# A change to a kernel

A Trainium2 kernel in Tile. Each change is traced through the code before it is run; then its result is given, and at the end why.

## The inputs

From the reference program:

~~~python
D_MODEL = 1024
BATCH = 1
SEQ = 256
DEPTH = 1
HG_HEADS = 4
HG_HEAD_K = 128
HG_HEAD_V = 128
HG_KEY = HG_HEADS * HG_HEAD_K
HG_VAL = HG_HEADS * HG_HEAD_V
GLA_HEADS = 4
GLA_HEAD_K = 64
GLA_HEAD_V = 128
GLA_KEY = GLA_HEADS * GLA_HEAD_K
GLA_VAL = GLA_HEADS * GLA_HEAD_V
GLA_GATE_RANK = 16
GLA_GATE_NORMALIZER = 16.0
MIX_WIDTH = HG_VAL + GLA_VAL
IN_SPLITS = (HG_KEY, HG_KEY, HG_VAL, HG_VAL, GLA_KEY, GLA_KEY, GLA_VAL, GLA_GATE_RANK, GLA_VAL)
IN_WIDTH = sum(IN_SPLITS)
CHUNK = 64
PEER_HEADS = 8
PEER_N_KEYS = 128
PEER_N_EXPERTS = PEER_N_KEYS * PEER_N_KEYS
PEER_QUERY_DIM = 256
PEER_HALF = PEER_QUERY_DIM // 2
PEER_TOPK = 16
PEER_BLOCK = 128
EPS = 1e-6
N_BRANCH = 4
BRANCH_W = D_MODEL // 2
DN_HEADS = 4
DN_DK = BRANCH_W // DN_HEADS
DN_DV = BRANCH_W // DN_HEADS
DN_CHUNK = 64
CONV_W = 4
GM_GROUPS = 4
GM_CH = BRANCH_W // GM_GROUPS
GM_CHUNK = 128
SW_HEADS = 8
SW_KV_HEADS = 2
SW_HD = BRANCH_W // SW_HEADS
SW_WINDOW = 128
SW_BLOCK = 128
MEM_LEN = 256
def setup_inputs(seed=0):
    out = dict(first_inputs(seed))
    for name, value in second_inputs(seed + 1).items():
        if name != "x":
            out[name + "_2"] = value
    return out
def setup_inputs(seed=0):
    import zlib
    import numpy as np
    out = dict(_drawn_inputs(seed))
    spreads = {}
    factors = {'hg_lower_logits': 4.292,
     'hg_norm_g': 3.03,
     'gla_norm_g': 2.877,
     'norm_mem_2': 6.334,
     'sinks_2': 120.897,
     'dn_norm_2': 4.532,
     'gm_norm_2': 8.0,
     'spatial_b_2': 5.462,
     'norm2_g': 2.878}
    for name, (base, spread) in spreads.items():
        noise = np.random.default_rng([zlib.crc32(name.encode()), seed]).standard_normal(out[name].shape)
        drawn = base * np.exp(spread * noise) if base else spread * noise
        out[name] = __import__('jax').numpy.asarray(drawn.astype(out[name].dtype))
    for name, factor in factors.items():
        out[name] = (out[name] * factor).astype(out[name].dtype)
    return out
~~~

## The kernel

This version passes the check below. Parts that the changes do not touch are left out, as marked.

~~~python
from contextlib import ExitStack
import numpy as np
import concourse.bass as bass
import concourse.tile as tile
from concourse import mybir
from concourse._compat import with_exitstack
F32 = mybir.dt.float32
F32R = mybir.dt.float32r
BF = mybir.dt.bfloat16
I32 = mybir.dt.int32
U32 = mybir.dt.uint32
AF = mybir.ActivationFunctionType
OP = mybir.AluOpType
AX = mybir.AxisListType
PSUM = bass.MemoryType.PSUM
P = 128
T = 256
NB = T // P
D = 1024
# ... lines 20 to 28 stand in the diff
LEVELS = (1, 2, 4, 8, 16, 32, 64)
C_N1, C_NP, C_NM, C_BG, C_HG, C_CW, C_SB = 0, 8, 16, 24, 26, 34, 82
C_END = 86
# ... lines 32 to 41 stand in the diff
    live = list(gens)
    while live:
        for g in list(live):
            try:
                next(g)
            except StopIteration:
                live.remove(g)
def weave(main, fill, rate):
    due, more, i = 0.0, True, 0
    for waits in main:
        if waits is True:
            next(fill)
            yield
            continue
        due += rate(i) if callable(rate) else rate
        i += 1
        while more and due >= 1.0:
            due -= 1.0
            try:
                next(fill)
            except StopIteration:
                more = False
        yield
    yield from fill
def pace(main, step, fills, gap):
    now, wake = 0.0, {f: 0.0 for f in fills}
    def go(f):
        try:
            r = next(f)
# ... lines 71 to 83 left out
def until(d, *keys):
    for _ in range(10000):
        if all(k in d for k in keys):
            return
        yield True
    raise KeyError(keys)
def chain(*gens):
    for g in gens:
        yield from g
@with_exitstack
def kernel_body(ctx, tc, I, out, dbg=None):
    nc = tc.nc
    dbg = dbg or {}
# ... lines 97 to 102 stand in the diff
    def slot(name, dt=F32):
# ... lines 104 to 114 stand in the diff
        return t.rearrange("p (c n) -> p c n", c=2)
    def load_to(n, queue=nc.sync):
        while state["next"] < min(n, 4 * G_END):
            i = state["next"]
            raw[i] = slot(f"w{i}")
            queue.dma_start(out=raw[i], in_=I["wts"][4 * STREAM[i // 4] + i % 4])
            state["next"] += 1
    def cut(x, hi, lo, eng=None):
        S.copy(hi, x)
        (eng or V).tensor_tensor(out=lo, in0=x, in1=hi.bitcast(F32), op=OP.subtract)
# ... lines 125 to 131 stand in the diff
    def wt(g, c):
        i = 4 * g + c // 2
        load_to(i + 1 + state["depth"])
        cut_to(i + 1 + state["ahead"])
        return chunks(raw[i])[:, c % 2]
    def wt2(g, c):
        wt(g, c)
        return [p[:, c % 2] for p in parts[4 * g + c // 2]]
    xv = I["x"].rearrange("o (b p) d -> p (o b) d", p=P)
    xr = [slot(f"x{b}") for b in range(NB)]
    mats = cpool.tile([P, 4, P], F32, name="mats")
    ident, tri, low, up = [mats[:, i] for i in range(4)]
    chan = cpool.tile([P, C_END], F32, name="chan")
    lvl = cpool.tile([P, 7, P], F32, name="lvl")
    w_low = slot("w_low")
    w_glow, w_gup = w_low[:, :KC * 16].rearrange("p (c n) -> p c n", c=KC), w_low[:16, 512:768]
    rows = cpool.tile([P, R_END], F32, name="rows")
    nc.sync.dma_start(out=xr[0], in_=xv[:, 0])
    nc.sync.dma_start(out=mats, in_=I["mats"])
    nc.sync.dma_start(out=xr[1], in_=xv[:, 1])
    nc.sync.dma_start(out=chan, in_=I["chan"])
    load_to(4)
    nc.sync.dma_start(out=w_glow, in_=I["w_glow"].rearrange("p (c n) -> p c n", c=KC))
    nc.sync.dma_start(out=w_gup, in_=I["gla_w_gate_up"][0])
    load_to(6)
    nc.sync.dma_start(out=rows, in_=I["rows"][:, :R_END].to_broadcast([P, R_END]))
    load_to(8)
    nc.sync.dma_start(out=lvl, in_=I["lvl"])
    def row(i, name, queue=S):
        t = slot(name)
        queue.dma_start(out=t, in_=I["gains"][i:i + 1].to_broadcast([P, D]))
# ... lines 163 to 170 left out
    G.iota(iota16, pattern=[[1, 16]], base=0, channel_multiplier=0, allow_small_or_imprecise_dtypes=True)
    def bank(name, tag="pj"):
        return psum.tile([P, 512], F32, tag=tag, name=name)
    def bank4(name, tag="ps"):
        return bank(name, tag).rearrange("p (a b) -> p a b", b=P)
    def small(name, *shape, dt=F32, bufs=2):
        return work.tile([P, *shape], dt, tag=name, name=name, bufs=bufs)
    def rstd(ss, n, scale, name, eps=EPS):
        t = small(f"rsa{n}", n)
        V.tensor_scalar(t, ss, scale, eps, op0=OP.mult, op1=OP.add)
        r = small(f"rsb{n}", n)
        if state["pool"]:
            G.tensor_tensor(out=r, in0=t, in1=mhalf.to_broadcast([P, n]), op=OP.pow)
            return r
        ri, u = r.bitcast(I32), small(f"rsc{n}", n)
        V.tensor_single_scalar(ri, t.bitcast(I32), 1, op=OP.logical_shift_right)
        V.tensor_scalar(ri, ri, -1.0, float(0x5F3759DF), op0=OP.mult, op1=OP.add)
        for _ in range(3):
            V.scalar_tensor_tensor(u, r, -0.5, r, op0=OP.mult, op1=OP.mult)
            V.tensor_tensor(out=u, in0=u, in1=t, op=OP.mult)
            V.scalar_tensor_tensor(r, u, 1.5, r, op0=OP.add, op1=OP.mult)
        return r
    state["pool"] = True
    def row_rstd(x, width, name, junk=None):
        ss = small("ss", 1)
        j = slot(f"{name}_sq") if junk is None else junk
        S.activation(j[:, :width], x, AF.Square, accum_out=ss)
        return rstd(ss, 1, 1.0 / width, name)
    def rstd2(ss):
        t = small("rst2", 2)
        V.tensor_scalar(t[:, 0:1], ss[:, 0:1], ss[:, 1:2], EPS, op0=OP.add, op1=OP.add)
        G.tensor_tensor(out=t[:, 1:2], in0=t[:, 0:1], in1=mhalf, op=OP.pow)
        return t[:, 1:2]
    def halves_rstd(x, junk, adds, meanwhile=lambda: None):
        ss = small("ssh", 2)
        for nh in range(2):
            s = slice(nh * 512, (nh + 1) * 512)
            adds[nh](s)
            S.activation(junk[:, s], x[:, s], AF.Square, scale=D ** -0.5, accum_out=ss[:, nh:nh + 1])
# ... lines 210 to 212 left out
    def transposed(x, put, n=KC, scale=None):
        for h in range(n // 4):
            pt = bank4("pt")
            for c in range(4):
                cc = 4 * h + c
                if scale is None:
                    TE.transpose(pt[:, c], x[:, cc * P:(cc + 1) * P], ident)
                else:
                    TE.matmul(pt[:, c], x[:, cc * P:(cc + 1) * P], scale, start=True, stop=True)
            yield
            put(h, pt)
        yield
    def put_into(dst):
        def put(h, pt):
            o = dst[:, 4 * h:4 * h + 4]
            if h % 2:
                V.tensor_copy(o, pt)
            else:
                S.copy(o, pt)
        return put
    def gained(o, pt, gain, h):
        V.tensor_tensor(out=o, in0=pt, in1=gain[:, 4 * h:4 * h + 4, None].to_broadcast([P, 4, P]), op=OP.mult)
    def mm3(ps, first, second, start, stop):
        (fh, fl), (sh, sl) = first, second
        TE.matmul(ps, fh, sh, start=start, stop=False)
        TE.matmul(ps, fh, sl, start=False, stop=False)
        TE.matmul(ps, fl, sh, start=False, stop=stop)
    def proj_tok(g, xT, name, n=KC, c0=0, w0=0):
        ps = bank(name)
        for c in range(n):
            x = xT(c0 + c)
            if isinstance(x, tuple):
                mm3(ps, x, wt2(g, w0 + c), c == 0, c == n - 1)
            else:
                TE.matmul(ps, x, wt(g, w0 + c), start=c == 0, stop=c == n - 1)
            if c % 2:
                yield
        return ps
    def proj_chan(ps, g, cb, xT):
        s = slice(cb * P, (cb + 1) * P)
        for c in range(KC):
            x = xT(c)
            if isinstance(x, tuple):
                mm3(ps, [w[:, s] for w in wt2(g, c)], x, c == 0, c == KC - 1)
            else:
                TE.matmul(ps, wt(g, c)[:, s], x, start=c == 0, stop=c == KC - 1)
    def scaled(x, name):
        xs = slot(f"{name}_s")
# ... lines 261 to 273 stand in the diff
                for c in range(4):
                    S.activation(t[:, c], pt[:, c], AF.Copy, scale=chan[:, C_N1 + 4 * h + c:C_N1 + 4 * h + c + 1])
            cut(t, xh[h][:, :, tb], xl[h][:, :, tb])
        xs = scaled(xr[b], f"n1{b}")
        yield
        yield from transposed(xs, put)
    def xT_all(c):
        return xh[c // 4][:, c % 4], xl[c // 4][:, c % 4]
    def xT_of(b):
        def f(c):
            return tuple(t[c // 4][:, c % 4, b * P:(b + 1) * P] for t in (xh, xl))
        return f
# ... lines 286 to 288 left out
    gls_ = slot3("gls", 2 * KC, 16, F32R)
    gls = gls_[:, :KC], gls_[:, KC:]
    def bounds():
        V.tensor_tensor(out=lb[:, 0], in0=l0, in1=l1, op=OP.max)
        V.tensor_tensor(out=lb[:, 1], in0=l0, in1=lb[:, 0], op=OP.subtract)
        V.tensor_tensor(out=lb[:, 2], in0=l1, in1=lb[:, 0], op=OP.subtract)
        S.activation(lb[:, 1:3], lb[:, 1:3], AF.Exp)
        V.tensor_tensor(out=lb[:, 3], in0=lb[:, 1], in1=lb[:, 2], op=OP.add)
        V.reciprocal(lb[:, 4], lb[:, 3])
        V.tensor_tensor(out=fb, in0=lb[:, 2], in1=lb[:, 4], op=OP.mult)
        V.tensor_scalar(fb, fb, 0.5, None, op0=OP.mult)
        V.tensor_tensor(out=fa, in0=lb[:, 1], in1=lb[:, 4], op=OP.mult)
        V.tensor_tensor(out=fa, in0=fa, in1=fb, op=OP.add)
        V.tensor_scalar(nfb, fb, -1.0, None, op0=OP.mult)
        cut(w_glow, gls[0], gls[1])
    q1 = [slot3(f"q1{b}", 6) for b in range(NB)]
    k1 = [slot3(f"k1{b}", 6) for b in range(NB)]
    f1 = [slot3(f"f1{b}", 6) for b in range(NB)]
    v1 = [slot3(f"v1{b}", 8) for b in range(NB)]
    og = [slot3(f"og{b}", 8) for b in range(NB)]
    def chan_pair(g, hh, name):
        ps = bank(name)
        for j in range(2):
            proj_chan(ps[:, j * T:(j + 1) * T], g, 2 * hh + j, xT_all)
        return ps
    def by_block(ap, b):
        return ap.rearrange("p (j b t) -> p j b t", j=2, b=NB)[:, :, b]
    def front_chan():
        two = psum.tile([P, 2, 512], F32, tag="acc", bufs=1, name="hf")
        pss = [bank("hf"), bank("hf"), two[:, 0], two[:, 1]]
        for c in range(KC):
            for cb in range(4):
                mm3(pss[cb][:, :T], [w[:, cb * P:(cb + 1) * P] for w in wt2(G_IN, c)], xT_all(c), c == 0, c == KC - 1)
        for h in range(4):
            th = small("th", 512)[:, :T]
            S.activation(th, pss[h][:, :T], AF.Tanh, scale=0.5)
            for b in range(NB):
                t = th[:, b * P:(b + 1) * P]
# ... lines 327 to 333 stand in the diff
        glow = slot("glow")[:16, :T]
        V.tensor_copy(glow, ps[:16, :T])
        for hh in range(2):
            ps = chan_pair(G_IN + 1, hh, "hq")
            th = small("th", 512)
            S.activation(th, ps, AF.Tanh, scale=0.5)
            ph = slot("ph")[:, :512]
            S.activation(ph, ps, AF.Copy, scale=0.5)
            for b in range(NB):
                V.scalar_tensor_tensor(q1[b][:, 2 * hh:2 * hh + 2], by_block(th, b), 1.0, by_block(ph, b),
                                       op0=OP.add, op1=OP.mult)
            if hh == 0:
                pz = bank("gz")
                for j in range(2):
                    TE.matmul(pz[:, j * T:(j + 1) * T], w_gup[:, j * P:(j + 1) * P], glow, start=True, stop=True)
                za, zm = small("th", 512), slot("zm")[:, :512]
                for j in range(2):
                    bg = chan[:, C_BG + j:C_BG + j + 1]
                    s = slice(j * T, (j + 1) * T)
                    S.activation(za[:, s], pz[:, s], AF.Abs, bias=bg)
                    V.tensor_scalar(zm[:, s], pz[:, s], bg, 0.0, op0=OP.add, op1=OP.min)
                S.activation(za, za, AF.Exp, scale=-1.0)
                S.activation(za, za, AF.Ln, bias=one)
                V.tensor_tensor(out=zm, in0=zm, in1=za, op=OP.subtract)
                for b in range(NB):
                    S.activation(f1[b][:, 4:6], by_block(zm, b), AF.Exp, scale=1.0 / 16.0)
            yield
        ps = chan_pair(G_IN + 2, 0, "gq")
        for b in range(NB):
            S.activation(q1[b][:, 4:6], by_block(ps, b), AF.Copy, scale=64.0 ** -0.5)
        yield
        ps = chan_pair(G_IN + 2, 1, "gk")
        for b in range(NB):
            S.copy(k1[b][:, 4:6], by_block(ps, b))
        yield
    def gate_tok(dst, ps, gain):
        th = small("th", 512)
        S.activation(th, ps, AF.Tanh, scale=0.5)
# ... lines 372 to 390 stand in the diff
        return (h, 0, P) if h < 4 else (4 + (h - 4) // 2, 64 * (h % 2), 64 * (h % 2) + 64)
    def halves(t, m):
        v = t.rearrange("p a (n two m) -> p a n two m", two=2, m=m)
        return v[:, :, :, 0], v[:, :, :, 1]
    mx = {}
    def mixer_levels(b, lag):
# ... lines 397 to 400 left out
        fill = G if b == 0 else V
# ... lines 402 to 404 left out
        todo = []
        def scores(level, kt, qt):
            m = LEVELS[level - 1] if level else 0
            for i0, hs in ((0, (0, 1, 2, 3)), (4, (4, 6)), (6, (5, 7))):
# ... lines 409 to 421 left out
                todo.append((level, o, mask, ps))
        def place():
            for level, o, m, ps in todo:
# ... lines 425 to 428 left out
            todo.clear()
        scores(0, k, q)
        yield
        for m in LEVELS:
            sh = [P, 6, P // (2 * m), m]
            (p0, p1), (s0, _) = halves(pfx, m), halves(sfx, m)
# ... lines 435 to 440 left out
            for _ in range(lag):
# ... lines 442 to 447 left out
        if b + 1 < NB:
# ... lines 449 to 453 left out
    def mixer_state(b):
        _, ql, kl = mx[b]
        for g0, g1 in ((0, 4), (4, 6)):
            pt = bank4("kst_p")
            for t in range(g0, g1):
                TE.transpose(pt[:, t - g0], kl[:, t], ident)
# ... lines 460 to 473 left out
    def mixer_out(b):
        sc, ql, _ = mx[b]
        mix = slot("mix")
        ss = small("ss8", 8)
        pos = []
        for g in range(2):
            po = bank4("o1")
            pos.append(po)
# ... lines 482 to 489 left out
        for g, po in enumerate(pos):
            sq = small("th", 512).rearrange("p (a b) -> p a b", a=4)
            S.activation(sq, po, AF.Square)
            V.tensor_reduce(out=ss[:, 4 * g:4 * g + 4], in_=sq, axis=AX.X, op=OP.add)
            if b == 0:
                rs.append(rstd(ss[:, 4 * g:4 * g + 4], 4, 1.0 / P, "on"))
                if g == 0:
                    V.tensor_tensor(out=mixes[g], in0=po, in1=og[b][:, 0:4], op=OP.mult)
# ... lines 498 to 500 left out
        for g, (m, r) in enumerate(zip(mixes, rs)):
            if b or g:
                V.tensor_tensor(out=m, in0=pos[g], in1=og[b][:, 4 * g:4 * g + 4], op=OP.mult)
# ... lines 504 to 507 left out
        def put(h, pt):
            cut(pt, *[t[:, 4 * h:4 * h + 4] for t in mixT])
        yield from transposed(mix, put_into(mixT) if b else put)
        for nh in range(2):
            ps = yield from proj_tok(G_OUT + nh, lambda c: mixT[:, c] if b else tuple(t[:, c] for t in mixT), "wo")
            o = xr[b][:, nh * 512:(nh + 1) * 512]
            V.tensor_tensor(out=o, in0=ps, in1=o, op=OP.add)
            if b == 0:
                if nh == 0:
# ... lines 517 to 523 stand in the diff
    gw = [cpool.tile([P, 8, 16], F32, name=f"gw{b}") for b in range(NB)]
    act = cpool.tile([P, 8, 16], F32, name="act")
    hn, hnT, rowt, score = {}, {}, {}, {}
    def load_keys():
        rowt["n2"] = row(0, "row_n2")
        sk = [slot3(f"skT{i}", 8) for i in range(2)]
        for i in range(2):
            S.dma_start(out=sk[i], in_=I["skT"][:, i * 1024:(i + 1) * 1024].rearrange("p (h n) -> p h n", h=8))
        rowt["sk"] = sk
    def peer_norm(b):
        if b:
            hn[b] = slot(f"hn{b}")
            r = row_rstd(xr[b], D, "n2", hn[b])
            V.scalar_tensor_tensor(hn[b], xr[b], r, rowt["n2"], op0=OP.mult, op1=OP.mult)
        else:
            r = rstd2(score["ss"])
            for s in (slice(0, 512), slice(512, D)):
                V.scalar_tensor_tensor(hn[b][:, s], xr[b][:, s], r, rowt["n2"][:, s], op0=OP.mult, op1=OP.mult)
        hnT[b] = slot3(f"hnT{b}", 8)
        yield
        yield from transposed(hn[b], put_into(hnT[b]))
    def top8(src, vals, idxs, i):
        o = slice(8 * i, 8 * i + 8)
        if i:
            V.match_replace(out=src, in_to_replace=vals[:, 0:8], in_values=src, imm_value=-3.0e38)
        V.max(out=vals[:, o], in_=src)
        V.max_index(idxs[:, o], vals[:, o], src)
    def peer_scores(b, h):
        if b and (b, h // 4) not in score:
            score[b, h // 4] = slot3(f"score{h // 4}", 8)
# ... lines 554 to 560 stand in the diff
        yield
        psc = bank4("psc")
        for j in range(2):
            k = 2 * h + j
            TE.matmul(psc[:, j], qT[:, j], rowt["sk"][k // 8][:, k % 8], start=True, stop=True)
        s = score[b, h // 4][:, 2 * (h % 4):2 * (h % 4) + 2] if b else small("sc2", 2, P)
# ... lines 567 to 569 left out
    def first_scores():
        ps = [bank("pq"), bank("pq")]
        qT = [small("qT", 2, P)[:, j] for j in range(2)]
        for j in range(2):
            proj_chan(ps[j][:, :P], G_Q, j, lambda c: hnT[0][:, c])
        psc = [bank("psc", "ps")[:, :P] for j in range(2)]
# ... lines 576 to 579 left out
    routed = {}
    def peer_select(b, h):
        yield from until(score, (b, "of", h))
        s = score[b, "of", h]
        tv, ti = small("tv", 2, 16), small("ti", 2, 16, dt=U32)
# ... lines 585 to 588 left out
        cand = small("cand", 16, 16, bufs=1)
        best, pos = small("best", 16), small("pos", 16, dt=U32)
        V.tensor_tensor(out=cand, in0=tv[:, 0, :, None].to_broadcast([P, 16, 16]),
                        in1=tv[:, 1, None, :].to_broadcast([P, 16, 16]), op=OP.add)
        flat = cand.rearrange("p a b -> p (a b)")
        tif = small("tif", 2, 16, dt=BF)
        def places(c0, c1):
            n, c = c1 - c0, slice(c0, c1)
            pa = small("pa", 2, 16, dt=U32)[:, :, :n]
            V.tensor_single_scalar(pa[:, 0], pos[:, c], 4, op=OP.logical_shift_right)
            V.tensor_single_scalar(pa[:, 1], pos[:, c], 15, op=OP.bitwise_and)
            paf = small("paf", 2, 16, dt=BF)[:, :, :n]
            V.tensor_copy(paf, pa)
            sel = small("sel", 2, 16)[:, :, :n]
            oh = small("oh", 2, 16, 16, bufs=1, dt=BF)[:, :, :n]
# ... lines 604 to 606 left out
            V.tensor_reduce(out=sel, in_=oh, axis=AX.X, op=OP.add)
            V.scalar_tensor_tensor(idx[b][:, h, c], sel[:, 0], 128.0, sel[:, 1], op0=OP.mult, op1=OP.add)
# ... lines 609 to 615 left out
        nm, es, ex = small("nm", 1), small("es", 1), small("ex", 16)
        S.activation(nm, best[:, 0:1], AF.Copy, scale=-1.0)
        S.activation(ex, best, AF.Exp, bias=nm, accum_out=es)
        places(8 if first else 0, 16)
        routed[b, h] = True
        yield
        V.reciprocal(es, es)
# ... lines 623 to 683 stand in the diff
            V.tensor_tensor(out=x[:, s], in0=x[:, s], in1=a.rearrange("p a n -> p (a n)")[:, s], op=OP.add)
        def scale(s):
            V.scalar_tensor_tensor(x[:, s], x[:, s], r, nf[:, s], op0=OP.mult, op1=OP.mult)
        r = halves_rstd(x, junk, (add, add))
        cut_to(4 * Z_GV + 1, G)
# ... lines 689 to 696 stand in the diff
        hh2[b] = slot3(f"hh{b}", 8, P, F32R), slot3(f"hl{b}", 8, P, F32R)
        def put(h, pt):
# ... lines 699 to 705 stand in the diff
        yield
        V.scalar_tensor_tensor(xr[b], xr[b], r, rowt["nf"], op0=OP.mult, op1=OP.mult)
        dump("x2", xr[b], lambda d: d[b * P:(b + 1) * P])
        yield
    mk, mv = {}, {}
    def memory():
        memT = []
        for b in range(NB):
            t = slot(f"mem{b}")
            S.dma_start(out=t, in_=I["mem"].rearrange("o (b p) d -> p (o b) d", p=P)[:, b])
            memT.append(slot3(f"memT{b}", 8))
            def put(h, pt):
                gained(memT[b][:, 4 * h:4 * h + 4], pt, chan[:, C_NM:C_NM + 8], h)
            ts = scaled(t, f"nm{b}")
            yield
            yield from transposed(ts, put)
        mk[0] = slot3("mk", 4, T)
        for b in range(NB):
            ps = bank("mk")
            for j in range(4):
                proj_chan(ps[:, j * P:(j + 1) * P], G_MEM, j, lambda c: memT[b][:, c])
# ... lines 727 to 729 left out
        for b in range(NB):
            ps = yield from proj_tok(G_MEM + 1, lambda c: memT[b][:, c], "mv")
# ... lines 732 to 735 left out
    def pre2(b):
        hT[b] = slot3(f"hT{b}", 8)
        def put(h, pt):
            s = slice(4 * h, 4 * h + 4)
            gained(hT[b][:, s], pt, chan[:, C_NP:C_NP + 8], h)
        xs = scaled(xr[b], f"np{b}")
        yield
        yield from transposed(xs, put)
    def pre2_cut(b):
        hh2[b] = slot3(f"hh{b}", 8, P, F32R), slot3(f"hl{b}", 8, P, F32R)
        cut(hT[b], *hh2[b])
# ... lines 747 to 751 left out
    def qkv(b):
        qkvT = []
        for g in range(3):
            ps = bank("qkv")
            for cb in range(4):
                proj_chan(ps[:, cb * P:(cb + 1) * P], G_QKV + b * AGAIN + g, cb, h_of(b))
                yield
            yield
            raw_ = slot("qkvr")[:, :4 * (P + 3)].rearrange("p (a b) -> p a b", a=4)
# ... lines 761 to 765 left out
            if b + 1 < NB:
# ... lines 767 to 769 left out
            for cb in range(4):
                cw = chan[:, C_CW + 4 * (4 * g + cb):C_CW + 4 * (4 * g + cb) + 4]
                S.activation(dst[:, cb], raw_[:, cb, 0:P], AF.Copy, scale=cw[:, 0:1])
                for tap in range(1, 4):
                    V.scalar_tensor_tensor(dst[:, cb], raw_[:, cb, tap:tap + P], cw[:, tap:tap + 1],
                                           dst[:, cb], op0=OP.mult, op1=OP.add)
                if cb % 2:
                    yield
            th = small("th", 512).rearrange("p (a b) -> p a b", b=P)
            S.activation(th, dst, AF.Tanh, scale=0.5)
            V.scalar_tensor_tensor(dst, th, 1.0, dst, op0=OP.add, op1=OP.mult)
            qkvT.append(dst)
            yield
        B2["qkvT", b] = qkvT
    def small_proj(b):
        ws = B2["w_small"]
        ps = bank("swk")
        for c in range(KC):
# ... lines 788 to 800 left out
        ps = bank(name)
# ... lines 802 to 826 left out
        V.tensor_tensor(out=z, in0=ba[:, 4:8], in1=rows[:, R_DT:R_DT + 4], op=OP.add)
        V.scalar_tensor_tensor(g, z, -1.0, z, op0=OP.mult, op1=OP.min)
        S.activation(g, g, AF.Exp)
        S.activation(g, g, AF.Ln, bias=one)
# ... lines 831 to 834 left out
        V.scalar_tensor_tensor(g, z, 0.0, g, op0=OP.max, op1=OP.add)
        V.scalar_tensor_tensor(g, g, -1.0, nea, op0=OP.mult, op1=OP.mult)
        V.tensor_scalar(beta, beta, 0.5, 0.5, op0=OP.mult, op1=OP.add)
        yield
        ps = bank4("gc")
# ... lines 840 to 846 left out
        V.tensor_tensor(out=ekd, in0=ps[:, 0, 4:8], in1=gc, op=OP.subtract)
        S.activation(egc, gc, AF.Exp)
        S.activation(ekd, ekd, AF.Exp)
        V.tensor_scalar(hb, beta, 0.5, None, op0=OP.mult)
# ... lines 851 to 856 left out
        S.activation(dL, dL, AF.Exp, scale=-1.0)
        yield
        V.scalar_tensor_tensor(nbe, beta, -1.0, egc, op0=OP.mult, op1=OP.mult)
        V.tensor_tensor(out=dT, in0=dT, in1=tri[:, None, :].to_broadcast([P, 4, P]), op=OP.mult)
        V.tensor_tensor(out=dL, in0=dL, in1=low[:, None, :].to_broadcast([P, 4, P]), op=OP.mult)
        return beta, egc, ekd, nbe, hb, dT, dL
    st = {}
    def deltanet(b):
# ... lines 865 to 867 left out
        X = slot3("X", 8)
# ... lines 869 to 871 left out
        ps = bank4("l2p")
# ... lines 873 to 897 left out
        pq = bank4("kq")
# ... lines 899 to 901 left out
        V.tensor_tensor(out=dT, in0=pq, in1=dT, op=OP.mult)
# ... lines 903 to 912 left out
        V.tensor_tensor(out=X[:, 4:8], in0=idb, in1=Lm, op=OP.subtract)
# ... lines 914 to 922 left out
        for i in range(2, 8):
# ... lines 924 to 934 left out
            lo, hi = [h_[:, 0:4] for h_ in halves(X, LEVELS[i - 1])][0], [h_[:, 4:8] for h_ in halves(X, LEVELS[i - 1])][1]
# ... lines 936 to 982 left out
        V.tensor_reduce(out=ss, in_=o[:, 4:8], axis=AX.X, op=OP.add)
# ... lines 984 to 1006 left out
    def branch_T(n, b, z=None):
# ... lines 1008 to 1010 left out
            V.tensor_tensor(out=y, in0=y, in1=B2[z, "of", b], op=OP.mult)
# ... lines 1012 to 1015 left out
        def put(h, pt):
            cut(pt, *parts_)
        yield from transposed(y, put, n=4)
# ... lines 1019 to 1035 left out
        ps = bank4("sp")
# ... lines 1037 to 1066 left out
        V.tensor_reduce(out=m, in_=sc, axis=AX.X, op=OP.max)
        V.scalar_tensor_tensor(m, m, sc_, sk, op0=OP.mult, op1=OP.max)
        V.tensor_scalar(nm, m, -1.0, None, op0=OP.mult)
        V.tensor_tensor(out=es, in0=sk, in1=m, op=OP.subtract)
# ... lines 1071 to 1076 left out
        V.tensor_tensor(out=su, in0=su, in1=es, op=OP.add)
# ... lines 1078 to 1102 left out
        V.tensor_tensor(out=y.rearrange("p (h d) -> p h d", h=8), in0=po.rearrange("p (h d) -> p h d", h=8),
                        in1=su[:, :, None].to_broadcast([P, 8, 64]), op=OP.mult)
        B2["y", UP_C, b] = y
        yield
    def memory_attn(b):
# ... lines 1108 to 1112 left out
        for hp in range(2):
# ... lines 1114 to 1123 left out
            for j in range(2):
                h = 2 * hp + j
                S.activation(s[:, j], ps[:, j], AF.Exp, scale=sc_, bias=m[:, h:h + 1], accum_out=su[:, h:h + 1])
            yield
            pt = bank4("mt")
            for j in range(4):
                TE.transpose(pt[:, j], s[:, j // 2, (j % 2) * P:(j % 2 + 1) * P], ident)
# ... lines 1131 to 1134 left out
        po = bank4("mo")
# ... lines 1136 to 1140 left out
        y = slot(f"ym{b}")[:, :512]
        V.tensor_tensor(out=y.rearrange("p (h d) -> p h d", h=4), in0=po,
                        in1=su[:, :, None].to_broadcast([P, 4, P]), op=OP.mult)
# ... lines 1144 to 1146 left out
    def gate_proj(n):
        for b in range(NB):
            gates[b, n] = slot(f"gate{b}{n}")
        for nh in range(2):
            for b in range(NB):
                ps = yield from proj_tok(G_GATE + 3 * n + nh, h2_of(b), "gate")
                S.activation(gates[b, n][:, nh * 512:(nh + 1) * 512], ps, AF.Tanh, scale=0.5)
                yield
    mg = {}
    def merge(n):
        order = [(nh, b) for nh in range(2) for b in range(NB)] if n < 3 else [
            (nh, b) for b in range(NB) for nh in range(2)]
        for nh, b in order:
            yield from until(yT, (b, n))
            ps = yield from proj_tok(G_GATE + 3 * n + 2, lambda c: (yT[b, n][0][:, c], yT[b, n][1][:, c]), "up", n=4, w0=4 * nh)
            s = slice(nh * 512, (nh + 1) * 512)
            gt = gates[b, n][:, s]
            if n == 0:
                if nh == 0:
                    mg[b] = slot(f"mg{b}")
                V.scalar_tensor_tensor(mg[b][:, s], gt, 1.0, ps, op0=OP.add, op1=OP.mult)
            else:
                V.scalar_tensor_tensor(gt, gt, 1.0, ps, op0=OP.add, op1=OP.mult)
                V.tensor_tensor(out=mg[b][:, s], in0=mg[b][:, s], in1=gt, op=OP.add)
            yield
    fin = {}
    def finish_T(b):
        fin[b] = slot3(f"mh{b}", 8, P, F32R), slot3(f"ml{b}", 8, P, F32R)
        def put(h, pt):
            hi, lo = [t[:, 4 * h:4 * h + 4] for t in fin[b]]
            S.activation(hi, pt, AF.Copy, scale=0.5)
            V.scalar_tensor_tensor(lo, pt, 0.5, hi.bitcast(F32), op0=OP.mult, op1=OP.subtract)
        yield from transposed(mg[b], put)
    def finish(b):
        mh, ml = fin[b]
        o = slot(f"o{b}")
        ss = small("ssh", 2)
        for nh in range(2):
            ps = yield from proj_tok(G_O2 + nh, lambda c: (mh[:, c], ml[:, c]), "o2")
            S.activation(small("th", 512), ps, AF.Square, scale=D ** -0.5, accum_out=ss[:, nh:nh + 1])
            if nh:
                r = rstd2(ss)
            s = slice(nh * 512, (nh + 1) * 512)
            V.tensor_tensor(out=o[:, s], in0=ps, in1=rowt["np"][:, s], op=OP.mult)
            yield
        for nh in range(2):
            s = slice(nh * 512, (nh + 1) * 512)
            V.scalar_tensor_tensor(o[:, s], o[:, s], r, xr[b][:, s], op0=OP.mult, op1=OP.add)
            nc.sync.dma_start(out=out[0][b * P:(b + 1) * P, s], in_=o[:, s])
        yield
    def both(f, *a, **k):
        for b in range(NB):
            yield from f(*a, b, **k)
    n0, n1 = norm1(0), norm1(1)
    for g, n in ((n0, 0), (n1, 0), (n0, 0), (n1, 1), (n0, 1), (n1, 2), (n0, 3), (n1, 4)):
        next(g, None)
        cut_to(n)
    run(n0, n1)
    bounds()
    state.update(ahead=3, share=3)
    run(front_chan())
# ... lines 1208 to 1235 stand in the diff
    def block2_consts():
        rowt["nf"] = row(1, "row_nf")
        wsm = [slot3(f"wsm{i}", 3, 264) for i in range(3)]
        for c in range(KC):
            S.dma_start(out=wsm[c // 3][:, c % 3], in_=I["w_small"][:, c * 264:(c + 1) * 264])
        B2["w_small"] = wsm
# ... lines 1242 to 1245 left out
        S.dma_start(out=swT, in_=I["swT"].rearrange("p (g t) -> p g t", g=4))
        V.tensor_tensor(out=swT, in0=swT, in1=tri[:, None, :].to_broadcast([P, 4, P]), op=OP.mult)
        B2["swT"] = swT
    def routes():
        for h in range(1, 8):
            if h == 4:
                state["scored"] = True
            yield from peer_scores(0, h)
            yield from peer_select(0, h)
# ... lines 1255 to 1261 stand in the diff
        for h in range(8):
            yield from until(score, (0, "of", h))
            yield from peer_scores(1, h)
        yield from step(block2_consts)
        state["depth"] = 4
        yield from memory()
        yield from until(routed, ("out", 0))
        yield from pre2(0)
        yield from small_proj(0)
        yield from qkv(0)
        yield from q_proj(G_SWQ, "swq", 0)
        yield from q_proj(G_XMQ, "xmq", 0)
        state["depth"] = 0
        yield from deltanet(0)
# ... lines 1276 to 1286 stand in the diff
        return 0.0 if state["left"] <= LAST else 1.0 if i < 14 else 0.3 if i < 75 else 0.5 if i < 500 else 1.0
    run(weave(weave(peer(), routes(), rate_routes), shadow(), rate_shadow))
    state["pool"] = True
    rowt["gm"] = slot("row_gm")[:, :512]
    state["share"] = SHARE
    state["ahead"] = -1
    lo, sp = last_out(1), chain(spatial_u(Z_GU, "gmu", [0]), spatial_u(Z_GV, "gmv", [0]))
    next(lo)
    for _ in range(4):
        next(sp)
    next(lo)
    for _ in range(2):
        next(sp)
    run(lo, sp)
    state.update(depth=4, ahead=3)
    run(spatial_u(Z_GU, "gmu", [1]))
    run(spatial_u(Z_GV, "gmv", [1]))
    def tail_main():
        yield from small_proj(1)
        yield from qkv(1)
        yield from q_proj(G_SWQ, "swq", 1)
        yield from q_proj(G_XMQ, "xmq", 1)
        yield from z_silu(Z_GZ, "zgm")
        yield from z_silu(Z_SW, "zsw")
        yield from z_silu(Z_XM, "zxm")
        yield from z_silu(Z_DN, "zdn", gain=rows[:, R_DN:R_DN + P])
# ... lines 1313 to 1317 left out
        for waits in merge(3):
            yield waits
            i += waits is not True
            if i > 6:
                next(turned, None)
# ... lines 1323 to 1325 left out
        yield from both(branch_T, UP_C, z="zsw")
        yield from memory_attn(1)
        yield from both(branch_T, UP_M, z="zxm")
# ... lines 1329 to 1333 left out
        yield from both(branch_T, UP_A, z="zdn")
    rowt["np"] = row(2, "row_np", nc.sync)
    nc.sync.dma_start(out=rowt["gm"], in_=I["rows"][:, R_GM:R_GM + 512].to_broadcast([P, 512]))
    pace(tail_main(), 1.4, (tail_delta(), tail_spatial(0), tail_spatial(1), tail_rest()), 2.2)
    run(finish(0), finish_T(1))
    run(finish(1))
def pack(inputs):
    a = {k: np.asarray(v) for k, v in inputs.items()}
    f = np.float32
    def tiles(w):
# ... lines 1344 to 1348 left out
    o = np.concatenate([[0], np.cumsum([512, 512, 512, 512, 256, 256, 512, 16, 512])])
    hq, hf, hi, hg, gq, gk, gv, gl, gg = [w[:, o[i]:o[i + 1]] for i in range(9)]
    o = np.concatenate([[0], np.cumsum([1536, 512, 4, 4, 1024, 512, 512, 128, 128, 512, 512, 512, 4096])])
    dq, dz, db, da, guv, gz, sq, sk, sv, sz, xq, xz, gt = [w2[:, o[i]:o[i + 1]] for i in range(13)]
    main = np.concatenate([hf, hq, gq, gk, hi, gv, hg, gg], 1)
    wq = a["peer_w_q"][0]
    sq = sq.reshape(D, 2, 4, 64).transpose(0, 2, 1, 3).reshape(D, 512)
    main2 = np.concatenate([dq, sq, xq, guv, gz, sz, xz, dz], 1)
    up = a["w_up_2"][0]
    wts = [tiles(main), tiles(a["w_out"][0]), tiles(wq), tiles(a["w_mem_kv_2"][0]), tiles(main2)]
    for n in (1, 2, 3, 0):
        wts += [tiles(gt[:, 1024 * n:1024 * (n + 1)]), tiles(up[n])]
    wts += [tiles(a["w_out_2"][0])]
    def kmajor(m):
        k, n = m.shape
        return np.ascontiguousarray(m.reshape(k // P, P, n).transpose(1, 0, 2).reshape(P, -1))
    def cols(v):
        return v.reshape(-1, P).T
    chan = np.concatenate([
# ... lines 1368 to 1371 left out
    rows = np.concatenate([a["hg_norm_g"][0], a["gla_norm_g"][0], a["dn_norm_2"][0], a["a_log_2"][0],
                           a["dt_bias_2"][0], a["sinks_2"][0], a["gm_norm_2"][0]])[None]
    gains = np.stack([a["norm2_g"][0], a["norm_f_g"], a["norm_post_2"][0]])
    i = np.arange(P)
    eye = np.eye(P, dtype=f)
    tri = (i[:, None] <= i[None, :]).astype(f)
    low = (i[:, None] > i[None, :]).astype(f)
    mats = np.stack([eye, tri, low, low.T], 1)
    x = i[:, None] ^ i[None, :]
    lv = [(x >= m) & (x < 2 * m) & (i[:, None] < i[None, :]) for m in LEVELS]
    lvl = np.stack(lv, 1).astype(f)
    skT = a["peer_sub_keys"][0].reshape(16, P, P).transpose(2, 0, 1).reshape(P, 16 * P)
    swT = a["spatial_w_2"][0].transpose(2, 0, 1).reshape(P, 4 * P)
# ... lines 1385 to 1398 stand in the diff
        aps[name] = nc.dram_tensor(f"in_{name}_dram", v.shape, mybir.dt.from_np(v.dtype),
                                   kind="ExternalInput").ap()
    out = nc.dram_tensor("out_0_dram", (1, T, D), F32, kind="ExternalOutput").ap()
    with tile.TileContext(nc) as tc:
        kernel_body(tc, aps, out)
    r = _run(nc, [arrays], core_ids=[0])
    return r.results[0]["out_0_dram"]
~~~

## The check

Each version is built for the chip and then run in the instruction-level simulator with its race detector on. The run must end, and the outputs must be finite and agree with the reference within bounds. A version can fail by a data race, a semaphore race, a deadlock, NaN or inf, wrong values, a read of memory that it has not written, or a refusal by the build. The simulator fills memory that was never written with NaN and refuses most reads of bytes that still belong to an earlier tile. Tile gives a tile its slot at its first write; tiles of one tag take their slots in the order in which the code first writes them, while other ready work may be reordered; a deadlock over slots is found when the kernel is built.

## Change 1, to the kernel above

~~~diff
--- before.py
+++ after.py
@@ -20,9 +20,9 @@
 KC = D // P
 EPS = 1e-6
 NEG = -1.0e30
-AHEAD = 5
-LAG = 12
-N_SLOT = 45
+AHEAD = 3
+LAG = 2
+N_SLOT, N_PAIR = 34, 7
 ZW = 7.0
 SHARE, AH, LAST = 2, 2, 4
 SC_OF = (0, 1, 2, 3, 4, 6, 5, 7)
@@ -32,10 +32,10 @@
 R_HN, R_GN, R_DN, R_AL, R_DT, R_SK = 0, 128, 256, 384, 388, 392
 R_END = R_GM = 400
 M_ID, M_TRI, M_LOW, M_UP = 0, 1, 2, 3
-(G_IN, G_V, G_G, G_OUT, G_Q, G_V2, G_MEM, G_QKV, G_SWQ, G_XMQ, Z_GU, Z_GV, G_AGAIN, Z_GZ, Z_SW, Z_XM, Z_DN, G_GATE,
- G_O2, G_END) = (0, 3, 5, 7, 9, 10, 15, 17, 20, 21, 22, 23, 24, 29, 30, 31, 32, 33, 45, 47)
+(G_IN, G_V, G_G, G_OUT, G_Q, G_MEM, G_QKV, G_SWQ, G_XMQ, Z_GU, Z_GV, G_AGAIN, Z_GZ, Z_SW, Z_XM, Z_DN, G_GATE,
+ G_O2, G_END) = (0, 3, 5, 7, 9, 13, 15, 18, 19, 20, 21, 22, 27, 28, 29, 30, 31, 43, 45)
 AGAIN = G_AGAIN - G_QKV
-STREAM = (*range(10), 3, 4, *range(10, 22), *range(15, 20), *range(22, 40))
+STREAM = (*range(22), *range(15, 20), *range(22, 40))
 SPLIT = ((G_IN, G_Q), (Z_GU, G_AGAIN), (Z_GZ, G_END))
 UP_B, UP_C, UP_M, UP_A = 0, 1, 2, 3
 def run(*gens):
@@ -97,6 +97,7 @@
     V, S, G, TE = nc.vector, nc.scalar, nc.gpsimd, nc.tensor
     cpool = ctx.enter_context(tc.tile_pool(name="consts", bufs=1))
     big = ctx.enter_context(tc.tile_pool(name="big", bufs=N_SLOT))
+    pairs = ctx.enter_context(tc.tile_pool(name="pairs", bufs=N_PAIR))
     work = ctx.enter_context(tc.tile_pool(name="work", bufs=2))
     psum = ctx.enter_context(tc.tile_pool(name="psum", bufs=3, space=PSUM))
     ctx.enter_context(tc.manual_schedule())
@@ -104,11 +105,13 @@
         return big.tile([P, 1024], dt, tag="slot", name=name)
     def slot3(name, n, w=P, dt=F32):
         return slot(name, dt)[:, :n * w].rearrange("p (a b) -> p a b", b=w)
+    def pair(name, dt=F32):
+        return pairs.tile([P, 2048], dt, tag="pair", name=name)
     def dump(name, ap, view):
         if name in dbg:
             nc.sync.dma_start(out=view(dbg[name]), in_=ap)
     raw, parts = {}, {}
-    state = {"next": 0, "cut": 0, "depth": 8, "ahead": 8, "share": 2}
+    state = {"next": 0, "cut": 0, "depth": 8, "ahead": N_PAIR - 2, "share": 2}
     def is_split(i):
         return any(4 * a <= i < 4 * b for a, b in SPLIT)
     def chunks(t):
@@ -125,7 +128,11 @@
     def cut_to(n, eng=None):
         for i in range(state["cut"], min(n, state["next"])):
             if is_split(i):
-                hi, lo = slot(f"wh{i}", F32R), slot(f"wl{i}", F32R)
+                if i // 4 in (Z_GV, G_O2 + 1):
+                    hi, lo = slot(f"wh{i}", F32R), slot(f"wl{i}", F32R)
+                else:
+                    wp = pair(f"wp{i}", F32R)
+                    hi, lo = wp[:, :1024], wp[:, 1024:]
                 cut(raw[i], hi, lo, eng or (G if state["pool"] and i % state["share"] == 0 else V))
                 parts[i] = chunks(hi), chunks(lo)
         state["cut"] = max(state["cut"], min(n, state["next"]))
@@ -261,13 +268,13 @@
         r = row_rstd(x, D, name, xs)
         V.tensor_scalar(xs, x, r, None, op0=OP.mult)
         return xs
-    xT = [slot3(f"xT{b}", 8) for b in range(NB)]
     xh = [slot3(f"xh{i}", 4, T, F32R) for i in range(2)]
     xl = [slot3(f"xl{i}", 4, T, F32R) for i in range(2)]
     def norm1(b):
         tb = slice(b * P, (b + 1) * P)
+        xT = slot3(f"xT{b}", 8)
         def put(h, pt):
-            t = xT[b][:, 4 * h:4 * h + 4]
+            t = xT[:, 4 * h:4 * h + 4]
             if b == 0:
                 gained(t, pt, chan[:, C_N1:C_N1 + 8], h)
             else:
@@ -327,7 +334,7 @@
                 V.tensor_scalar(f1[b][:, h], t, fb[:, h:h + 1], fa[:, h:h + 1], op0=OP.mult, op1=OP.add)
                 V.tensor_scalar(k1[b][:, h], t, nfb[:, h:h + 1], fb[:, h:h + 1], op0=OP.mult, op1=OP.add)
         yield
-        state["ahead"] = 8
+        state["ahead"] = N_PAIR - 2
         ps = bank("glow")
         for c in range(KC):
             mm3(ps[:16, :T], [w[:, c] for w in gls], xT_all(c), c == 0, c == KC - 1)
@@ -372,19 +379,23 @@
         V.scalar_tensor_tensor(th, th, 1.0, ps, op0=OP.add, op1=OP.mult)
         V.tensor_tensor(out=dst, in0=th.rearrange("p (h d) -> p h d", h=4),
                         in1=gain[:, None, :].to_broadcast([P, 4, P]), op=OP.mult)
-    def front_v(b):
-        for half in range(2):
-            if b == 0:
-                ps = yield from proj_tok(G_V + half, xT_of(b), "v")
-            else:
-                ps = yield from proj_tok(G_V2 + half, lambda c: xT[b][:, c], "v")
+    def front_both(g, put):
+        ps = [bank("vg") for _ in range(NB)]
+        for c in range(KC):
+            w = wt2(g, c)
+            for b in range(NB):
+                mm3(ps[b], xT_of(b)(c), w, c == 0, c == KC - 1)
+            yield
+        for b in range(NB):
+            put(b, ps[b])
+        yield
+    def front_v(half):
+        def put(b, ps):
             S.copy(v1[b][:, 4 * half:4 * half + 4], ps.rearrange("p (h d) -> p h d", h=4))
-            yield
-    def front_gate(b):
-        for half in range(2):
-            ps = yield from proj_tok(G_G + half, (lambda c: xT[b][:, c]) if b else xT_of(b), "g")
-            gate_tok(og[b][:, 4 * half:4 * half + 4], ps, rows[:, (R_HN, R_GN)[half]:(R_HN, R_GN)[half] + P])
-            yield
+        yield from front_both(G_V + half, put)
+    def front_gate(half):
+        gain = rows[:, (R_HN, R_GN)[half]:(R_HN, R_GN)[half] + P]
+        yield from front_both(G_G + half, lambda b, ps: gate_tok(og[b][:, 4 * half:4 * half + 4], ps, gain))
     s1 = slot3("s1", 8)
     G.memset(s1[:, 4:8], 0.0)
     def head_rows(h):
@@ -517,7 +528,7 @@
                     hn[b], score["ss"] = slot("hn0"), small("ssh", 2)
                 S.activation(hn[b][:, nh * 512:(nh + 1) * 512], o, AF.Square, scale=D ** -0.5,
                              accum_out=score["ss"][:, nh:nh + 1])
-                load_to(4 * G_Q + 6 + 6 * nh)
+                load_to(4 * G_Q + 4 + 2 * nh)
             yield
         dump("h1", xr[b], lambda d: d[b * P:(b + 1) * P])
     idx = [cpool.tile([P, 8, 16], I32, name=f"idx{b}") for b in range(NB)]
@@ -554,7 +565,7 @@
         pq = bank("pq")
         for j in range(2):
             g, cb = divmod(2 * h + j, 4)
-            proj_chan(pq[:, j * P:(j + 1) * P], G_Q + g + 2 * (g > 0), cb, lambda c: hnT[b][:, c])
+            proj_chan(pq[:, j * P:(j + 1) * P], G_Q + g, cb, lambda c: hnT[b][:, c])
             yield
         qT = small("qT", 2, P)
         S.copy(qT, pq[:, :2 * P].rearrange("p (j t) -> p j t", j=2))
@@ -623,61 +634,59 @@
         V.tensor_scalar(gw[b][:, h], ex, es, None, op0=OP.mult)
         routed[b, h, "w"] = True
         yield
-    def gather(table, b, h, s):
-        t = slot(table)
-        G.indirect_dma_start(out=t, out_offset=None, in_=I[table][0],
+    def gather(b, h, s):
+        t = pair("uv")
+        G.indirect_dma_start(out=t, out_offset=None, in_=I["peer_uv"],
                              in_offset=bass.IndirectOffsetOnAxis(ap=idx[b][:, h, s:s + 1], axis=0))
         return t
     acc = {}
     def peer():
         slots = [(b, h, s) for b in range(NB) for h in range(8) for s in range(16)]
-        todo = []
-        for n in range(len(slots) + LAG):
-            if n < len(slots):
-                todo.append(("u", *slots[n]))
-            if n >= LAG:
-                todo.append(("v", *slots[n - LAG]))
-        tiles = {}
-        tiles = {}
-        for i in range(len(todo) + AHEAD):
-            state["left"] = len(todo) + AHEAD - i
-            if i < len(todo):
-                k, b, h, s = todo[i]
-                if k == "u":
-                    yield from until(routed, (b, h))
-                tiles[i] = gather("peer_" + k, b, h, s)
-            if i < AHEAD:
-                continue
-            k, b, h, s = todo[i - AHEAD]
-            t = tiles.pop(i - AHEAD)
-            if k == "u":
+        n = len(slots)
+        tiles, wv = {}, {}
+        for i in range(n + AHEAD + LAG):
+            state["left"] = 2 * (n + AHEAD + LAG - i)
+            if i < n:
+                yield from until(routed, slots[i][:2])
+                tiles[i] = gather(*slots[i])
+            yield
+            j = i - AHEAD
+            if 0 <= j < n:
+                b, h, s = slots[j]
+                t = tiles[j][:, :D]
                 V.scalar_tensor_tensor(t, t, 1.0, hn[b], op0=OP.mult, op1=OP.mult,
                                        accum_out=act[:, h, s:s + 1])
-                if s % 8 == 7:
-                    yield from until(routed, (b, h, "w"))
-                    sl = slice(s - 7, s + 1)
-                    ge = small("ge", 8)
-                    S.activation(ge, act[:, h, sl], AF.Gelu)
-                    V.tensor_tensor(out=gw[b][:, h, sl], in0=gw[b][:, h, sl], in1=ge, op=OP.mult)
-            else:
+                yield from until(routed, (b, h, "w"))
+                ge = small("ge", 1)
+                wv[j] = small("wv", 1, bufs=4)
+                S.activation(ge, act[:, h, s:s + 1], AF.Gelu)
+                S.activation(wv[j], ge, AF.Copy, scale=gw[b][:, h, s:s + 1])
+                if not on_dve(*slots[j]):
+                    dg[j] = small("dg", P, bufs=3)
+                    S.activation(dg[j], ident, AF.Copy, scale=wv[j])
+            j -= LAG
+            if j >= 0:
+                b, h, s = slots[j]
+                t = tiles.pop(j)[:, D:]
                 if h == 0 and s == 0:
                     acc[b] = psum.tile([P, 2, 512], F32, tag="acc", bufs=1, name=f"acc{b}")
-                if b == NB - 1 and h == 7 and s >= 8 and s % 2 == 0:
-                    V.scalar_tensor_tensor(xr[b], t, gw[b][:, h, s:s + 1], xr[b], op0=OP.mult, op1=OP.add)
+                if on_dve(*slots[j]):
+                    V.scalar_tensor_tensor(xr[b], t, wv[j], xr[b], op0=OP.mult, op1=OP.add)
                 else:
-                    dg = small("dg", P, bufs=3)
-                    S.activation(dg, ident, AF.Copy, scale=gw[b][:, h, s:s + 1])
                     for nh in range(2):
-                        TE.matmul(acc[b][:, nh], dg, t[:, nh * 512:(nh + 1) * 512],
+                        TE.matmul(acc[b][:, nh], dg[j], t[:, nh * 512:(nh + 1) * 512],
                                   start=h == 0 and s == 0, stop=h == 7 and s == 15)
                 if b == NB - 1 and h == 7 and 8 <= s < 12:
                     load_to(4 * Z_GU + 2 * (s - 7), S)
-                    if s == 9:
-                        routed["gu"] = True
                 if h == 7 and s == 15 and b + 1 < NB:
                     run(peer_out(b))
                     routed["out", b] = True
-            yield
+                if n <= i < n + 4:
+                    cut_to(4 * Z_GU + 1 + i - n, G if i % 2 else V)
+            yield
+    dg = {}
+    def on_dve(b, h, s):
+        return b == NB - 1 and h == 7 and s >= 8 and s % 2 == 0
     def last_out(b):
         x, junk, a, nf = xr[b], hn[b], acc[b], rowt["nf"]
         def add(s):
@@ -689,8 +698,8 @@
         yield
         r2 = halves_rstd(x, junk, (scale, scale), lambda: cut_to(4 * Z_GV + 2, V))
         dump("x2", x, lambda d: d[b * P:(b + 1) * P])
-        dg = small("dg", P, bufs=3)
-        V.tensor_scalar(dg, ident, r2, None, op0=OP.mult)
+        dr = small("dg", P, bufs=3)
+        V.tensor_scalar(dr, ident, r2, None, op0=OP.mult)
         cut_to(4 * Z_GV + 4, G)
         yield
         hT[b] = slot3(f"hT{b}", 8)
@@ -699,7 +708,7 @@
             s = slice(4 * h, 4 * h + 4)
             gained(hT[b][:, s], pt, chan[:, C_NP:C_NP + 8], h)
             cut(hT[b][:, s], *[t[:, s] for t in hh2[b]])
-        yield from transposed(x, put, scale=dg)
+        yield from transposed(x, put, scale=dr)
     def peer_out(b):
         V.tensor_tensor(out=xr[b], in0=xr[b], in1=acc[b].rearrange("p a n -> p (a n)"), op=OP.add)
         r = row_rstd(xr[b], D, "nf")
@@ -1208,28 +1217,16 @@
     half_gains = rows[:, :R_AL].rearrange("p (a b) -> p a b", b=P)
     V.tensor_scalar(half_gains, half_gains, 0.5, None, op0=OP.mult)
     state.update(depth=7, ahead=3)
-    run(weave(chain(front_v(0), front_gate(0)), mixer_levels(0, 2), 1.0))
+    run(weave(chain(front_v(0), front_v(1), front_gate(0), front_gate(1)), mixer_levels(0, 2), 0.5))
     state["depth"] = 0
     load_to(4 * G_Q + 2)
     load_keys()
-    def front_rest():
-        yield from front_gate(1)
-        yield from front_v(1)
-    rest = front_rest()
-    def after(g, n, k):
-        for h, m in ((g, n), (rest, k)):
-            for _ in range(m):
-                next(h, None)
-    mo, pn = mixer_out(0), peer_norm(0)
-    after(mo, 2, 2)
-    run(mo)
-    load_to(53)
-    after(pn, 1, 2)
-    run(pn)
+    run(mixer_out(0))
+    load_to(4 * G_Q + 8)
+    run(peer_norm(0))
     first_scores()
     run(peer_select(0, 0), mixer_state(0))
-    load_to(54)
-    state["pool"] = False
+    state.update(pool=False, ahead=0)
     def step(f, *a):
         f(*a)
         yield
@@ -1255,7 +1252,6 @@
         for h in range(8):
             yield from peer_select(1, h)
     def shadow():
-        yield from rest
         yield from mixer_levels(1, 1)
         yield from mixer_out(1)
         yield from peer_norm(1)
@@ -1276,11 +1272,6 @@
         yield from sliding(0)
         yield from memory_attn(0)
         pre2_cut(0)
-        yield from until(routed, "gu")
-        yield
-        for i in range(4):
-            cut_to(4 * Z_GU + 1 + i)
-            yield
     def rate_routes(i):
         return 1.0 if i < 11 else 0.31
     def rate_shadow(i):
@@ -1385,14 +1376,14 @@
     r = {
         "x": a["x"], "mats": mats, "chan": chan, "rows": rows, "gains": gains, "lvl": lvl, "wts": np.concatenate(wts),
         "w_glow": kmajor(gl), "gla_w_gate_up": a["gla_w_gate_up"], "skT": skT, "swT": swT,
-        "peer_u": a["peer_u"], "peer_v": a["peer_v"], "mem": a["mem_2"],
+        "peer_uv": np.concatenate([a["peer_u"][0], a["peer_v"][0]], 1), "mem": a["mem_2"],
         "w_small": kmajor(np.concatenate([sk, sv, db, da], 1)),
     }
     return {k: np.ascontiguousarray(v) for k, v in r.items()}
 def kernel(**inputs):
     import concourse.bacc as _bacc
     from concourse.bass_utils import run_bass_kernel_spmd as _run
-    nc = _bacc.Bacc("TRN2", target_bir_lowering=False, num_devices=1)
+    nc = _bacc.Bacc("TRN2", target_bir_lowering=False, num_devices=1, dynamic_dma_scratch_size=4096)
     arrays, aps = {}, {}
     for name, v in pack(inputs).items():
         arrays[f"in_{name}_dram"] = v
~~~

### Trace

1. Hunks in order.
 - Constants: AHEAD 3, LAG 2, 34 slots, new N_PAIR 7.
 - Group table and STREAM lose the second copy of groups 3 and 4.
 - New pool `pairs`, tag "pair", 8 KiB tiles.
 - `ahead` becomes 5 in two places.
 - `cut_to` puts hi and lo in one pair, except for Z_GV and G_O2+1.
 - `xT` moves into `norm1`.
 - `front_both` uses two "pj" banks.
 - `load_to` counts and the G_Q index change.
 - `gather` reads `peer_uv`, one pair per expert.
 - `peer` is rewritten, with tags "ge", "wv", "dg".
 - `last_out` renames `dg` to `dr`.
 - The driver drops `rest` and the "gu" wait.
 - `pack` joins u and v; DMA scratch becomes 4096.

2. Do the group numbers still name the right weights? There are 19 names and 19 values. STREAM has 22+5+18 = 45 entries, matching G_END. `main` fills tiles 0-6, w_out 7-8, wq 9-12, memory 13-14, dq 15-17, sq 18, xq 19, guv 20-21, gz, sz, xz and dz 22-25, gates and ups 26-37, w_out_2 38-39. Z_GZ=27 maps to 22, G_GATE=31 to 26, G_O2=43 to 38. AGAIN=7 sends qkv(1) to entries 22-24, which are 15-17. `G_Q + g` gives 9..12. All indices agree.

3. Space: 45×4 = 180 KiB becomes 34×4 + 7×8 = 192 KiB, up 12 KiB. The Trainium skill gives the descriptor scratch as 16 KiB per partition; 4096 bytes returns 12 KiB. "wv" adds four small buffers, about 128 bytes with padding; "ge" shrinks inside its padding. The full total cannot be formed, since many tiles are in omitted lines. A small exposure remains. A gather has 128 rows; at 16 bytes per descriptor and two sides, one gather needs far less than 4096 bytes on each of the ring's partitions.

4. `xT` in `norm1`: its readers were `cut` in `put` and the removed b=1 lambdas in `front_v`, `front_gate`. `xT_of` and `xT_all` read xh and xl. Both are written by the `cut` for each block before `front_chan`, which follows `run(n0, n1)`. No stale name remains.

5. `front_both`: bank 0 takes block 0, bank 1 block 1, so `c == 0` starts do not clear each other's bits. "pj" has three buffers; of the next call's two banks, the second waits for the block-0 `put` read, which precedes it in program order. Tags pj 3, ps 3 and acc 2 make eight banks. Shapes: x chunk 128×128, weight 128×512, output 512 columns, one bank.

6. Can 7 pairs jam in the front? With ahead 5, `chan_pair(G_IN+1, 0)` at c=7 has i=7 and runs `cut_to(13)`. Tiles 4..7 are still needed by later passes, and 8..12 are wanted: nine against seven. So the ACT copy into pair 11 must wait for tile 4, last read in the hh=1 pass. Does that pass need ACT work behind the blocked copy?

7. Its pj allocations are hf, hf, glow, hq0, gz, hq1. hq0 and gz reuse the hf banks, whose tanh reads came before the block; hq1 reuses glow's bank, copied out earlier by `V.tensor_copy(glow, ...)`. The gz matmul needs only w_gup and glow. Hence TensorE reaches the end of hq1 with tiles 4..7 already cut, frees tile 4, then 5, and ACT resumes. In G_IN+2, tiles 8..11 are held, 12 waits, 13..16 are wanted: 15 and 16 wait on gk. gq takes hq0's bank, gk gz's; their ACT and DVE readers precede the blocked copies. This is a stall, not a cycle.

8. Front slots. While those copies wait, raw tiles stay: at most about 9 raw, xr 2, w_low 1, xh/xl 4, gls 1, s1 1, q1, k1 and f1 6, plus glow, ph and zm: at most about 27 of 34.

9. `peer` trips. i=0..2 only gather. i=3 computes act for j=0. i=5 consumes tile 0 after gather 5: six pairs live (0..5). A middle trip i=100 holds 95..100. At i=256 no gather occurs; tile 251 is consumed, then tile 80's weights are cut: 4+1. At i=259: tile 255 plus four weights, five. At i=260 tile 255 goes. Seven suffices. `load_to(82..88)` occurs at i=253..256, before `cut_to(81)` at 256. `cut_to(84)` at 259 finishes Z_GU.

10. Ordering of new values: `V...accum_out=act` writes, then Gelu into `ge`, Copy into `wv`, Copy into `dg`; these are separate tiles Tile tracks. `gw` is guarded by `until(routed, (b, h, "w"))`. `dg` lives for j-2..j, three buffers. `wv` has four. `on_dve` and dict `dg` are bound before the generator runs, and `last_out` no longer shadows `dg`. ACT with a [P,1] scale is legal.

11. Arithmetic: the u half is `[:, :D]`, the v half `[:, D:]`, matching the axis-1 concatenate. First matmul (h=0, s=0) starts, s=15 odd stops; `on_dve` takes even s only. Each contribution is gelu(act)·gw·v, as before.

12. Removed "gu" wait: it ordered the Z_GU cuts after loading; now both sit in `peer` in the order of step 9. Shadow groups 13..19 are not split, so `ahead=0` makes no pairs there. G_OUT for block 1 uses raw tiles only.

13. Slots in the peer phase: up to 8 G_OUT and 16 G_Q raw tiles, if all were live together with roughly 13 others, exceed 34. Does that happen? Routes run at 0.31 after 11 steps, so G_Q's third and fourth groups come near heads 4 and 6. Shadow begins directly with `mixer_levels(1, 1)`, then `mixer_out(1)`, which frees G_OUT, and no longer runs `rest` first. Gathers and Z_GU halves also left the "slot" tag. The exact peak rests on omitted lines.

14. Tail pairs with ahead 3: `gate_proj` reuses a group for both blocks, 4 held + 3 ahead = 7. `merge(3)` holds group 42 plus 172..174, again 7. G_O2 takes four pairs, and G_O2+1 goes to slots. Z_GU four pairs, Z_GV slots. Each fits exactly.

15. Weighing: no printed fault is certain. The risks are slot pressure at 34 and the few bytes of SBUF, both partly hidden. The riskiest new access is the pair reuse in the front under ahead 5, closed by `ps = bank(name)` not needing blocked ACT work. The forecast is a pass, with deadlock the next likeliest.

Verdict before the run: it passes the check (chance of passing: 73 in 100).

### Result

The version passed the check. It also gave the right result on a Trainium2 chip.

## Why change 1 passed

A near version deadlocked:

~~~text
DeadlockException: Deadlock detected!
Tile wp179_9151 (needed by I-9152, InstTensorCopy from kernel.py::126) is waiting for a slot of tag 'pair' of pool 'pairs' (bufs=7); all of that tag's slots are held by wp172_9002, wp173_9016, wp174_9027, wp175_9089, wp176_9107, wp177_9125, wp178_9138.
If the tiles on a line above must be live at the same time, raise bufs= for their tag or give some of them another tag.
  line 1393, in kernel: with tile.TileContext(nc) as tc:
~~~

From that version to this one:

~~~diff
--- before.py
+++ after.py
@@ -129,5 +129,5 @@
         for i in range(state["cut"], min(n, state["next"])):
             if is_split(i):
-                if Z_GV <= i // 4 < G_AGAIN:
+                if i // 4 in (Z_GV, G_O2 + 1):
                     hi, lo = slot(f"wh{i}", F32R), slot(f"wl{i}", F32R)
                 else:
~~~

The `pair` tag could most easily have broken in the last two projections. `finish` runs `G_O2 + nh` for nh 0 and 1, and the driver calls `run(finish(0), finish_T(1))` before `run(finish(1))`. Group 43 (tiles 172..175) is therefore read again for block 1, after block 0 has gone through group 44 (tiles 176..179). That is eight live tiles against `N_PAIR = 7`.

`if i // 4 in (Z_GV, G_O2 + 1):` sends group 44's hi and lo to `slot`, which leaves four pairs.

The near version's `Z_GV <= i // 4 < G_AGAIN` covers only group 21, so group 44 also took pairs. Its message shows this: wp179 waits while wp172 to wp178 hold all seven. wp172 to wp175 cannot be released before `finish(1)` reads them. wp176 to wp178 do not help either, because block 1 reads them later still. TensorE meets block 0's product with tile 179 before block 1's with tile 172, so the wait closes a cycle.

The rule is that a tag must have slots for all tiles live at once. The message states it, and the lifetimes come from the code.

The trace in hindsight. The forecast was right. Step 14 decided it by placing `G_O2+1` in slots, but it did not say that `finish(1)` rereads group 43. Step 15 named the front as riskiest, and no failing run shows a fault there.

One phrase in step 14 is false: "Each fits exactly". Z_GU and G_O2 take four of seven pairs; only the `gate_proj` and `merge(3)` counts reach seven.

The recount upholds step 6 (pairs 4..10 fill seven, 11 waits) and step 9 (six live pairs; cuts at i=256 to 259).

The pass settles the front wait, the SBUF total and the peak of the 34 slots. Steps 3, 8 and 13 rested there on omitted lines or rough counts.

To carry over. When cut weights move to a smaller tag, list which weight groups a later call for another block reads again, and count them together with the groups cut in between against that tag's bufs.
